# A change to a kernel

A Trainium2 kernel in Tile for eight cores. Each change is traced through the code before it is run; then its result is given, and at the end why.

## The inputs

From the reference program:

~~~python
D_MODEL = 1024
BATCH = 1
SEQ = 256
DEPTH = 2
DEC_BATCH = 1
DEC_SEQ = 256
PAST_LEN = 128
CHUNK = 128
A_GROUPS = 8
A_WIDTH = D_MODEL
A_GROUP_DIM = A_WIDTH // A_GROUPS
B_HEADS = 8
B_HEAD_DIM = D_MODEL // (2 * B_HEADS)
B_WIDTH = B_HEADS * 2 * B_HEAD_DIM
Q_BLOCK = 128
ATTN_SCALE = B_HEAD_DIM ** -0.5
N_BUCKETS = 32
MAX_DIST = 128
D_FF = 2816
CONV_W = 3
EPS = 1e-6
SPLITS = (A_WIDTH, 2 * A_WIDTH, 2 * A_WIDTH + B_WIDTH, 2 * A_WIDTH + 2 * B_WIDTH,
          2 * A_WIDTH + 3 * B_WIDTH, 2 * A_WIDTH + 3 * B_WIDTH + D_MODEL)
IN_COLS = 2 * A_WIDTH + 3 * B_WIDTH + 2 * D_MODEL
kernel_name = "hybrid_sgu_diffattn_encoder"
_drawn_inputs = setup_float32
def setup_float32(seed: int = 0) -> dict:
    key = jax.random.key(0)
    ks = jax.random.split(key, 20)
    f32 = jnp.float32
    nrm = lambda k, shape, scale: jax.random.normal(k, shape, f32) * scale
    return {
        "x_prompt": nrm(ks[0], (BATCH, SEQ, D_MODEL), 1.0),
        "x_sample": nrm(ks[1], (DEC_BATCH, DEC_SEQ, D_MODEL), 1.0),
        "rel_bias": nrm(ks[2], (N_BUCKETS, B_HEADS), 0.5),
        "g_mix": 1.0 + nrm(ks[3], (DEPTH, D_MODEL), 0.02),
        "w_in": nrm(ks[4], (DEPTH, D_MODEL, IN_COLS), D_MODEL ** -0.5),
        "sgu_g": 1.0 + nrm(ks[5], (DEPTH, A_WIDTH), 0.02),
        "sgu_w": nrm(ks[6], (DEPTH, A_GROUPS, CHUNK, CHUNK), 0.5 * CHUNK ** -0.5),
        "sgu_b": 1.0 + nrm(ks[7], (DEPTH, A_GROUPS, CHUNK), 0.1),
        "lam_qk": nrm(ks[8], (DEPTH, 4, B_HEAD_DIM), 0.1),
        "sub_g": 1.0 + nrm(ks[9], (DEPTH, 2 * B_HEAD_DIM), 0.02),
        "w_br": nrm(ks[10], (DEPTH, 2, A_WIDTH, D_MODEL), A_WIDTH ** -0.5),
        "w_out": nrm(ks[11], (DEPTH, D_MODEL, D_MODEL), D_MODEL ** -0.5),
        "g_ffn": 1.0 + nrm(ks[12], (DEPTH, D_MODEL), 0.02),
        "w_up": nrm(ks[13], (DEPTH, D_MODEL, 2 * D_FF), D_MODEL ** -0.5),
        "conv_w": nrm(ks[14], (DEPTH, CONV_W, 2 * D_FF), CONV_W ** -0.5),
        "conv_b": nrm(ks[15], (DEPTH, 2 * D_FF), 0.02),
        "w_down": nrm(ks[16], (DEPTH, D_FF, D_MODEL), D_FF ** -0.5),
        "g_final": 1.0 + nrm(ks[17], (D_MODEL,), 0.02),
    }
def setup_float32(seed=0):
    import zlib
    import numpy as np
    out = dict(_drawn_inputs(seed))
    spreads = {}
    factors = {'sgu_g': 8.0, 'sub_g': 5.281, 'g_ffn': 3.088, 'conv_b': 2.908, 'g_final': 2.869}
    for name, (base, spread) in spreads.items():
        noise = np.random.default_rng([zlib.crc32(name.encode()), seed]).standard_normal(out[name].shape)
        drawn = base * np.exp(spread * noise) if base else spread * noise
        out[name] = __import__('jax').numpy.asarray(drawn.astype(out[name].dtype))
    for name, factor in factors.items():
        out[name] = (out[name] * factor).astype(out[name].dtype)
    return out
def setup_inputs():
    return {k: jnp.asarray(v).astype(jnp.bfloat16) for k, v in setup_float32(0).items()}
~~~

## The kernel

This version passes the check below.

~~~python
import bisect
import math
from contextlib import ExitStack
import ml_dtypes
import numpy as np
import concourse.bass as bass
from concourse import mybir
ALL = [list(range(8))]
F32 = mybir.dt.float32
BF = mybir.dt.bfloat16
AF = mybir.ActivationFunctionType
OP = mybir.AluOpType
AX = mybir.AxisListType
C8 = ("core_a", "core_b", "hbm")
EPS = 1e-6
def input_shard_spec():
    return {
        "rel_bias": (None, C8),
        "sgu_g": (None, C8),
        "sgu_w": (None, C8, None, None),
        "sgu_b": (None, C8, None),
        "w_br": (None, None, None, C8),
        "w_out": (None, None, C8),
        "g_ffn": (None, C8),
        "w_down": (None, None, C8),
        "g_final": (C8,),
    }
def _bucket(rel):
    n = abs(rel)
    ret = 16 if rel > 0 else 0
    if n < 8:
        return ret + n
    for i, lim in enumerate((12, 16, 23, 32, 46, 64, 91)):
        if n < lim:
            return ret + 8 + i
    return ret + 15
def _tables():
    onehot = np.zeros((32, 511), np.float32)
    for j in range(511):
        onehot[_bucket(j - 255), j] = 1.0
    ident = np.eye(128, dtype=np.float32)
    both = np.concatenate([ident, ident[::-1]], axis=1)
    return onehot.astype(ml_dtypes.bfloat16), both.astype(ml_dtypes.bfloat16)
ENG = mybir.EngineType
MM = 0.131
class Op:
    def __init__(self, eng, dur, deps, fn, alloc, table, name):
        self.eng, self.dur, self.deps, self.fn = eng, dur, deps, fn
        self.alloc, self.table, self.name = alloc, table, name
        self.users, self.prio, self.start, self.end = [], 0.0, None, None
        self.last = None
        self.t = None
class Plan:
    LAT = {"PE": 0.2, "ACT": 0.16, "DVE": 0.1, "POOL": 0.08, "W": 0.75, "X": 0.45}
    BANKS = {"mm": 4, "at": 2, "sm": 2}
    def __init__(self):
        self.ops = []
    def add(self, eng, dur, deps, fn, alloc=None, table=None, name=""):
        deps = [d for d in deps if d is not None]
        op = Op(eng, dur, deps, fn, alloc, table, name)
        for d in deps:
            d.users.append(op)
        self.ops.append(op)
        return op
    def place(self):
        for op in reversed(self.ops):
            tail = max((u.prio for u in op.users), default=0.0)
            op.prio = op.dur + self.LAT[op.eng] + tail
        left = {op: len(op.deps) for op in self.ops}
        cand = [op for op in self.ops if not op.deps]
        free = dict.fromkeys(("PE", "ACT", "DVE", "POOL", "DMA"), 0.0)
        banks = {k: [0.0] * n for k, n in self.BANKS.items()}
        held = {}
        table = None
        order = []
        while cand:
            best = {}
            for op in cand:
                res = "DMA" if op.eng in "WX" else op.eng
                rdy = 0.0
                for d in op.deps:
                    same = d.eng == op.eng and op.eng == "PE"
                    rdy = max(rdy, d.end + (0.0 if same else self.LAT[d.eng]))
                if op.eng == "X":
                    rdy += 0.4
                elif op.eng == "W":
                    rdy += 1.4
                if op.alloc:
                    if not banks[op.alloc]:
                        continue
                    rdy = max(rdy, min(banks[op.alloc]))
                est = max(rdy, free[res])
                if op.table and table not in (None, op.table):
                    est += 1.0
                best.setdefault(res, []).append((est, op))
            if not best:
                raise RuntimeError("plan is stuck")
            res = min(best, key=lambda r: min(e for e, _ in best[r]))
            first = min(e for e, _ in best[res])
            est, op = max(((e, o) for e, o in best[res] if e <= first + 0.12), key=lambda eo: eo[1].prio)
            cand.remove(op)
            if op.alloc:
                b = banks[op.alloc]
                b.sort()
                i = max(bisect.bisect_right(b, est) - 1, 0)
                b.pop(i)
                held[op] = len(op.users)
            extra = 0.0
            if op.table:
                if table not in (None, op.table):
                    extra = 0.28
                table = op.table
            op.start = est
            op.end = est + op.dur + extra
            free[res] = op.end
            order.append(op)
            for d in set(op.deps):
                if d in held:
                    held[d] -= op.deps.count(d)
                    if held[d] == 0:
                        del held[d]
                        banks[d.alloc].append(max(u.end for u in d.users) + 0.15)
            for u in op.users:
                left[u] -= 1
                if left[u] == 0:
                    cand.append(u)
        assert len(order) == len(self.ops), "plan has a cycle"
        lead = {"W": 1.3, "X": 0.4}
        order.sort(key=lambda o: o.start - lead.get(o.eng, 0.0))
        return order
class Net:
    def __init__(self, tc, ins, outs, st):
        self.tc, self.nc, self.ins, self.outs = tc, tc.nc, ins, outs
        self.pool = st.enter_context(tc.tile_pool(name="keep", bufs=1))
        self.psum = st.enter_context(tc.tile_pool(name="psum", bufs=2, space=bass.MemoryType.PSUM))
        self.n = 0
        self.made = {}
        self.plan = Plan()
    def keep(self, shape, dt, name):
        return self.pool.tile(shape, dt, name=name)
    def tmp(self, shape, dt, name, bufs=1):
        return self.pool.tile(shape, dt, name=name, tag=name, bufs=bufs)
    def bank(self, tag, shape, dt=F32):
        return self.psum.tile(shape, dt, name=tag, tag=tag, bufs=Plan.BANKS[tag])
    def op(self, eng, dur, deps, fn, **kw):
        return self.plan.add(eng, dur, deps, fn, **kw)
    def load(self, dur, out, in_, deps=()):
        return self.op("W", dur, list(deps), lambda o: self.nc.sync.dma_start(out=out, in_=in_), name="load")
    def gather(self, dur, dst, src, deps):
        def go(o):
            cc = self.cc
            s = cc.sems[self.n]
            self.n += 1
            inc = cc.remote_dma_broadcast_einops(dst, src(), remote_sem=s, repeat="R p f -> S p R f")
            return cc.wait_inc(s, inc, acquire=[dst])
        return self.op("X", dur, deps, go, name="gather")
    def alloc(self):
        keep = self.keep
        mk = lambda sh, dt, nm: [keep(sh, dt, f"{nm}{b}") for b in range(2)]
        b0, b1, b2 = (mk([128, 8, 256], BF, f"ring{i}_") for i in range(3))
        self.ybuf, self.mbuf = [b0, b1], b2
        self.fbuf = [b0, b1, b2]
        self.xa = mk([128, 8, 256], BF, "xa")
        self.xb = mk([128, 8, 256], BF, "xb")
        self.xg0 = self.fin = self.xb
        self.ssa = [mk([128, 8, 2], F32, f"ssa{l}_") for l in range(2)]
        self.ssb = [mk([128, 8, 2], F32, f"ssb{l}_") for l in range(2)]
        self.ssv = [mk([128, 8, 2], F32, f"ssv{l}_") for l in range(2)]
        sh = []
        for g in (*self.fbuf, self.xa, self.xb, *self.ssa, *self.ssb, *self.ssv):
            sh += [t[:] for t in g]
        self.shared = sh
        self.x32 = mk([128, 256], F32, "x32_")
        self.qpad = mk([128, 2, 256], BF, "qpad")
        self.uppad = [[keep([128, 2, 258], BF, f"up{b}{i}") for i in range(3)] for b in range(2)]
        self.xtok = mk([128, 2, 1024], BF, "xtok")
        self.xown = mk([128, 2, 128], BF, "xown")
    def first_loads(self):
        nc, ins = self.nc, self.ins
        oh, ij = _tables()
        d_oh = nc.inline_tensor(oh, name="onehot_tab")
        d_ij = nc.inline_tensor(ij, name="ident_tab")
        self.oh_sb = self.keep([32, 511], BF, "oh")
        ij_sb = self.keep([128, 256], BF, "ij")
        self.ident, self.flip = ij_sb[:, 0:128], ij_sb[:, 128:256]
        self.g0 = self.keep([8, 128], BF, "g0row")
        names = ("x_prompt", "x_sample")
        xsrc = [ins[nm][0].rearrange("(c p) d -> p c d", p=128) for nm in names]
        def act(dur, out, in_):
            return self.op("W", dur, [], lambda o: nc.scalar.dma_start(out=out, in_=in_), name="first")
        self.l_x = [[None, None], [None, None]]
        self.l_x[0][0] = act(0.76, self.xtok[0][:, 0, :], xsrc[0][:, 0, :])
        self.l_ij = act(0.18, ij_sb[:], d_ij[:])
        self.l_x[0][1] = act(0.76, self.xtok[0][:, 1, :], xsrc[0][:, 1, :])
        self.l_g0 = act(0.02, self.g0[:], ins["g_mix"][0].rearrange("(k p) -> k p", p=128))
        for c in range(2):
            self.l_x[1][c] = act(0.76, self.xtok[1][:, c, :], xsrc[1][:, c, :])
        self.pid = pid = nc.sync.partition_id()
        self.weights(0)
        self.rb_sb = self.keep([32, 1], BF, "rbias")
        self.l_oh = [
            self.load(0.1, self.oh_sb[:], d_oh[:]),
            self.load(0.02, self.rb_sb[:], ins["rel_bias"][:, :]),
        ]
        own = bass.ds(pid * 128, 128)
        self.l_own = [self.load(0.36, self.xown[b][:], xsrc[b][:, :, own]) for b in range(2)]
        rows = self.rows = self.keep([8, 128], BF, "rows")
        self.l_rows = [
            self.load(0.01, rows[0:1, :], ins["g_mix"][1:2, own]),
            self.load(0.01, rows[1:3, :], ins["g_ffn"][:, :]),
            self.load(0.01, rows[3:5, :], ins["sgu_g"][:, :]),
            self.load(0.01, rows[5:7, :], ins["sub_g"][:, :]),
            self.load(0.01, rows[7:8, :], ins["g_final"][:].rearrange("(o c) -> o c", o=1)),
        ]
        self.crow = self.keep([16, 352], BF, "crow")
        self.l_crow = []
        for h in range(2):
            cols = bass.ds(pid * 352 + 2816 * h, 352)
            self.l_crow.append(
                self.load(0.01, self.crow[6 * h : 6 * h + 6, :], ins["conv_w"][:, :, cols].rearrange("l t c -> (l t) c"))
            )
            self.l_crow.append(self.load(0.01, self.crow[12 + 2 * h : 14 + 2 * h, :], ins["conv_b"][:, cols]))
        self.lamq = self.keep([128, 2, 4, 64], BF, "lamq")
        self.l_lam = self.load(
            0.36, self.lamq[:].rearrange("p l j d -> p (l j d)"),
            ins["lam_qk"][:, :, :].rearrange("l j d -> (l j d)").partition_broadcast(128),
        )
        self.sgub = self.keep([128, 2, 128], BF, "sgub")
        self.l_sgub = self.load(
            0.2, self.sgub[:].rearrange("p l t -> p (l t)"),
            ins["sgu_b"][:, 0, :].rearrange("l t -> (l t)").partition_broadcast(128),
        )
        self.sguw = self.keep([128, 2, 128], BF, "sguw")
        self.l_sguw = self.load(0.36, self.sguw[:], ins["sgu_w"][:, 0, :, :].rearrange("l t s -> t l s"))
        self.weights(1)
    def weights(self, l):
        keep, ins = self.keep, self.ins
        if l == 0:
            self.wv, self.wq, self.wbr, self.wo, self.wu, self.wd = [], [], [], [], [], []
            self.l_wv, self.l_wq, self.l_wbr, self.l_wo, self.l_wu, self.l_wd = [], [], [], [], [], []
        self.wv.append(keep([128, 8, 2, 128], BF, f"wv{l}"))
        self.wq.append([keep([128, 8, 128], BF, f"wq{l}_{j}") for j in range(5)])
        self.wbr.append(keep([128, 2, 8, 128], BF, f"wbr{l}"))
        self.wo.append(keep([128, 8, 128], BF, f"wo{l}"))
        self.wu.append(keep([128, 8, 2, 352], BF, f"wu{l}"))
        self.wd.append(keep([128, 8, 3, 128], BF, f"wd{l}"))
        src = ins["w_in"][l].rearrange("(k p) (j c) -> p k j c", p=128, c=1024)
        win = lambda dst, j: self.load(1.46, dst, src[:, :, j, bass.ds(self.pid * 128, 128)])
        self.l_wv.append([win(self.wv[l][:, :, i, :], j) for i, j in enumerate((1, 4))])
        self.l_wq.append([win(self.wq[l][i][:], j) for i, j in enumerate((2, 3, 0, 5, 6))])
        self.l_wbr.append([
            self.load(1.46, self.wbr[l][:, n, :, :], ins["w_br"][l, n].rearrange("(k p) c -> p k c", p=128))
            for n in range(2)
        ])
        self.l_wo.append(self.load(1.46, self.wo[l][:], ins["w_out"][l].rearrange("(k p) c -> p k c", p=128)))
        src2 = ins["w_up"][l].rearrange("(k p) (h c) -> p k h c", p=128, h=2)
        self.l_wu.append([
            self.load(1.0, self.wu[l][:, 4 * g : 4 * g + 4, h, :], src2[:, 4 * g : 4 * g + 4, h, bass.ds(self.pid * 352, 352)])
            for h in range(2) for g in range(2)
        ])
        src3 = ins["w_down"][l].rearrange("(r q) c -> q r c", q=352)
        self.l_wd.append([])
        for i in range(3):
            n = 128 if i < 2 else 96
            self.l_wd[l].append(self.load(1.46 * n / 128, self.wd[l][0:n, :, i, :], src3[128 * i : 128 * i + n, :, :]))
    def setup(self):
        nc, op = self.nc, self.op
        keep = self.keep
        self.ones = keep([128, 128], BF, "ones")
        nc.vector.memset(self.ones[:], 1.0)
        self.mhalf = keep([128, 2], F32, "mhalf")
        nc.gpsimd.memset(self.mhalf[:], -0.5)
        for b in range(2):
            nc.gpsimd.memset(self.qpad[b][:], 0.0)
            for i in range(3):
                nc.gpsimd.memset(self.uppad[b][i][:, :, 0:1], 0.0)
                nc.gpsimd.memset(self.uppad[b][i][:, :, 257:258], 0.0)
        self.g0c = keep([128, 8], F32, "g0c")
        self.cols = keep([128, 8], F32, "cols")
        self.conv = keep([128, 3, 16], F32, "convc")
        self.subg = keep([128, 2], F32, "subg")
        self.lam = keep([128, 2], F32, "lam")
        self.toep = keep([128, 384], BF, "toep")
        self.wst = keep([128, 2, 128], BF, "wst")
        hold = {}
        def tr(key, dst_shape, items):
            def go(o):
                hold[key] = self.bank("sm", dst_shape, BF)
                for dst, src, n in items(hold[key]):
                    r = nc.tensor.transpose(dst, src, self.ident[0:n, 0:n])
                return r
            return go
        p = op("PE", 0.1, [self.l_g0, self.l_ij], tr("g0", [128, 8], lambda t: [(t[:], self.g0[:], 8)]), alloc="sm")
        self.r_g0 = op("DVE", 0.1, [p], lambda o: nc.vector.tensor_copy(self.g0c[:], hold["g0"][:]))
        p = op("PE", 0.1, [*self.l_rows, self.l_ij], tr("rows", [128, 8], lambda t: [(t[:], self.rows[:], 8)]), alloc="sm")
        def cols(o):
            nc.vector.tensor_copy(self.cols[:], hold["rows"][:])
            for l in range(2):
                li = 0.8 - 0.6 * math.exp(-0.3 * l)
                r = nc.vector.tensor_scalar(
                    self.subg[:, l : l + 1], self.cols[:, 5 + l : 6 + l], 1.0 - li, None, op0=OP.mult
                )
            return r
        self.r_cols = op("DVE", 0.4, [p], cols)
        sizes = (128, 128, 96)
        p = op(
            "PE", 0.3, [*self.l_crow, self.l_ij],
            tr("conv", [128, 3, 16], lambda t: [
                (t[0:n, i, :], self.crow[:, 128 * i : 128 * i + n], 16) for i, n in enumerate(sizes)
            ]), alloc="sm",
        )
        def convc(o):
            for i, n in enumerate(sizes):
                r = nc.vector.tensor_copy(self.conv[0:n, i, :], hold["conv"][0:n, i, :])
            return r
        self.r_conv = op("DVE", 0.3, [p], convc)
        lexp = keep([128, 2, 2], F32, "lexp")
        lsum = keep([128, 4], F32, "lsum")
        def lam1(o):
            prod = keep([128, 2, 2, 64], F32, "lprod")
            nc.vector.tensor_tensor(prod[:], self.lamq[:, :, 0:4:2, :], self.lamq[:, :, 1:4:2, :], op=OP.mult)
            return nc.vector.tensor_reduce(lsum[:], prod[:].rearrange("p l j d -> p (l j) d"), axis=AX.X, op=OP.add)
        def lam2(o):
            for l in range(2):
                li = 0.8 - 0.6 * math.exp(-0.3 * l)
                d = keep([128, 1], F32, f"ld{l}")
                nc.vector.tensor_tensor(d[:], lexp[:, l, 1:2], lexp[:, l, 0:1], op=OP.subtract)
                r = nc.vector.tensor_scalar(self.lam[:, l : l + 1], d[:], -li, None, op0=OP.add)
            return r
        a = op("DVE", 0.8, [self.l_lam], lam1)
        a = op(
            "ACT", 0.2, [a],
            lambda o: nc.scalar.activation(lexp[:].rearrange("p l j -> p (l j)"), lsum[:], AF.Exp), table="exp",
        )
        self.r_lam = op("DVE", 0.5, [a], lam2)
        tb = keep([1, 512], BF, "tb")
        dt = nc.dram_tensor("bias_line", (1, 512), BF)
        def bias1(o):
            hold["b"] = self.bank("sm", [1, 511])
            return nc.tensor.matmul(hold["b"][:], self.rb_sb[:], self.oh_sb[:], start=True, stop=True)
        p = op("PE", 0.4, self.l_oh, bias1, alloc="sm")
        p = op("DVE", 0.6, [p], lambda o: nc.vector.tensor_copy(tb[:, 0:511], hold["b"][:]))
        p = self.load(0.02, dt[:, 0:511], tb[:, 0:511], [p])
        line = dt[:, :]
        self.r_toep = self.load(0.3, self.toep[:], bass.AP(line.tensor, 0, [[1, 128], [1, 384]]), [p])
        p = op(
            "PE", 0.2, [self.l_sguw, self.l_ij],
            tr("w", [128, 2, 128], lambda t: [(t[:, l, :], self.sguw[:, l, :], 128) for l in range(2)]), alloc="sm",
        )
        self.r_wst = op("DVE", 0.33, [p], lambda o: nc.vector.tensor_copy(self.wst[:], hold["w"][:]))
    def x_first(self, b):
        nc, op = self.nc, self.op
        xt = self.xtok[b]
        ss = self.tmp([128, 2], F32, f"ss0{b}")
        sq, xg = [], []
        for c in range(2):
            def square(o, c=c):
                junk = self.tmp([128, 1024], BF, "sqj")
                return nc.scalar.activation(junk[:], xt[:, c, :], AF.Square, accum_out=ss[:, c : c + 1])
            sq.append(op("ACT", 1.04, [self.l_x[b][c]], square))
            def flip(o, c=c):
                o.t = self.bank("mm", [128, 8, 128], BF)
                for k in range(8):
                    r = nc.tensor.transpose(o.t[:, k, :], xt[:, c, 128 * k : 128 * k + 128], self.ident)
                return r
            p = op("PE", 0.9, [self.l_x[b][c], self.l_ij], flip, alloc="mm")
            def scale(o, c=c, p=p):
                gb = self.g0c[:].unsqueeze(2).to_broadcast([128, 8, 128])
                return nc.vector.tensor_tensor(self.xg0[b][:, :, 128 * c : 128 * c + 128], p.t[:], gb, op=OP.mult)
            xg.append(op("DVE", 1.14, [p, self.r_g0], scale))
        def own(o):
            o.t = self.bank("mm", [128, 2, 128], BF)
            for c in range(2):
                r = nc.tensor.transpose(o.t[:, c, :], self.xown[b][:, c, :], self.ident)
            return r
        p = op("PE", 0.2, [self.l_own[b], self.l_ij], own, alloc="mm")
        x0 = op(
            "ACT", 0.28, [p],
            lambda o: nc.scalar.activation(self.x32[b][:].rearrange("p (c t) -> p c t", c=2), p.t[:], AF.Copy),
        )
        return dict(x=xg, ss=sq, ssap=ss, x32=x0)
    def power(self, deps, ms, name):
        r = self.tmp([128, 2], F32, name)
        o = self.op("POOL", 0.68, deps, lambda o: self.nc.gpsimd.tensor_tensor(r[:], ms[:], self.mhalf[:], op=OP.pow))
        return o, r
    def norm(self, b, key, deps, gathered, ssap=None, bcast=True):
        nc, op = self.nc, self.op
        ms = self.tmp([128, 2], F32, f"ms{b}{key}")
        def mean(o):
            s = ssap
            if s is None:
                s = self.tmp([128, 2], F32, f"s8{b}{key}")
                nc.vector.tensor_reduce(s[:], gathered[:].rearrange("p r c -> p c r"), axis=AX.X, op=OP.add)
            return nc.vector.tensor_scalar(ms[:], s[:], 1.0 / 1024, EPS, op0=OP.mult, op1=OP.add)
        o_ms = op("DVE", 0.28, deps, mean)
        o_r, r = self.power([o_ms], ms, f"r{b}{key}")
        if not bcast:
            return o_ms, ms, o_r, r, None, None
        dg = self.tmp([128, 2, 128], BF, f"dgr{b}")
        def diag(o):
            for c in range(2):
                i = nc.vector.tensor_scalar(dg[:, c, :], self.ident, r[:, c : c + 1], None, op0=OP.mult)
            return i
        o_d = op("DVE", 0.33, [o_r], diag)
        def spread(o):
            o.t = self.bank("sm", [128, 256])
            return nc.tensor.matmul(o.t[:], self.ones[:], dg[:].rearrange("p c t -> p (c t)"), start=True, stop=True)
        o_p = op("PE", MM, [o_d], spread, alloc="sm")
        rb = self.tmp([128, 256], F32, f"rb{b}{key}")
        o_rb = op("ACT", 0.264, [o_p], lambda o: nc.scalar.activation(rb[:], o_p.t[:], AF.Copy))
        return o_ms, ms, o_r, r, o_rb, rb
    def mms(self, deps, first, shape, items, tag="mm", parts=None):
        nc = self.nc
        def go(o):
            if first is None:
                o.t = self.bank(tag, shape)
            else:
                o.t = first.t
            for out, w, x, a, z in items(o.t):
                r = nc.tensor.matmul(out, w, x, start=a, stop=z)
            return r
        n = parts
        deps = list(deps) + ([first] if first is not None else [])
        return self.op("PE", n, deps, go, alloc=tag if first is None else None)
    def layer_mix(self, b, l, xin):
        nc, op = self.nc, self.op
        xg = self.xg0[b] if l == 0 else self.xb[b]
        xdeps = xin["x"]
        o_ms, ms, o_r, rt, o_rb, rb = self.norm(b, "m", xin["ss"], self.ssb[0][b], ssap=xin.get("ssap"))
        wv = self.wv[l]
        o_v = []
        for c in range(2):
            o_v.append(
                self.mms(
                    [*xdeps, *self.l_wv[l]], o_v[0] if o_v else None, [128, 2, 256],
                    lambda t, c=c: [
                        (t[:, c, :], xg[:, k, 128 * c : 128 * c + 128], wv[:, k, :, :].rearrange("p j c -> p (j c)"), k == 0, k == 7)
                        for k in range(8)
                    ], parts=8 * MM,
                )
            )
        ssv = self.tmp([128, 2], F32, f"ssvl{b}")
        vr = self.tmp([128, 2, 128], BF, f"vraw{b}")
        vb = self.tmp([128, 2, 128], BF, f"vb{b}")
        def squares(o):
            for c in range(2):
                junk = self.tmp([128, 128], BF, "sqv")
                r = nc.scalar.activation(junk[:], o_v[0].t[:, c, 0:128], AF.Square, accum_out=ssv[:, c : c + 1])
            return r
        o_sq = op("ACT", 0.5, o_v, squares)
        x_sv = self.gather(0.03, self.ssv[l][b][:], lambda: ssv[:], [o_sq])
        o_vr = op("DVE", 0.331, o_v, lambda o: nc.vector.tensor_copy(vr[:], o_v[0].t[:, :, 0:128]))
        def vscale(o):
            for c in range(2):
                r = nc.scalar.activation(vb[:, c, :], o_v[0].t[:, c, 128:256], AF.Copy, scale=rt[:, c : c + 1])
            return r
        o_vb = op("ACT", 0.5, [*o_v, o_r], vscale)
        def proj(js):
            first, outs = None, []
            for i, j in enumerate(js):
                o = self.mms(
                    [*xdeps, self.l_wq[l][j]], first, [128, 2, 256],
                    lambda t, i=i, j=j: [
                        (t[:, i, :], self.wq[l][j][:, k, :], xg[:, k, :], k == 0, k == 7) for k in range(8)
                    ], parts=8 * MM,
                )
                first = first or o
                outs.append(o)
            return outs
        o_qk = proj((0, 1))
        q, kk = self.qpad[b], self.tmp([128, 256], BF, f"kk{b}")
        def qscale(o):
            for m in range(2):
                sl = slice(64 * m, 64 * m + 64)
                r = nc.vector.scalar_tensor_tensor(
                    q[sl, m, :], o_qk[0].t[sl, 0, :], 0.125, rb[sl, :], op0=OP.mult, op1=OP.mult
                )
            return r
        o_q = op("DVE", 0.67, [o_qk[0], o_rb], qscale)
        o_k = op(
            "DVE", 0.335, [*o_qk, o_rb],
            lambda o: nc.vector.tensor_tensor(kk[:], o_qk[0].t[:, 1, :], rb[:], op=OP.mult),
        )
        o_u = proj((2,))
        u = self.tmp([128, 256], BF, f"u{b}")
        o_us = op(
            "DVE", 0.335, [*o_u, o_rb], lambda o: nc.vector.tensor_tensor(u[:], o_u[0].t[:, 0, :], rb[:], op=OP.mult)
        )
        o_g = proj((3, 4))
        gs = self.tmp([128, 2, 256], BF, f"gs{b}")
        tg = self.tmp([128, 2, 256], BF, f"tg{b}")
        o_gs = op(
            "DVE", 0.6, [*o_g, o_rb],
            lambda o: nc.vector.tensor_tensor(
                gs[:], o_g[0].t[:], rb[:].unsqueeze(1).to_broadcast([128, 2, 256]), op=OP.mult
            ),
        )
        o_tg = op("ACT", 0.52, [o_gs], lambda o: nc.scalar.activation(tg[:], gs[:], AF.Tanh, scale=0.5))
        mv = self.tmp([128, 2], F32, f"svm{b}")
        def vmean(o):
            e = self.tmp([128, 2], F32, f"sve{b}")
            s8 = self.tmp([128, 2], F32, f"sv8{b}")
            nc.vector.tensor_scalar(e[:], ms[:], EPS, None, op0=OP.mult)
            nc.vector.tensor_reduce(s8[:], self.ssv[l][b][:].rearrange("p r c -> p c r"), axis=AX.X, op=OP.add)
            return nc.vector.scalar_tensor_tensor(mv[:], s8[:], 1.0 / 1024, e[:], op0=OP.mult, op1=OP.add)
        o_mv = op("DVE", 0.4, [x_sv, o_ms], vmean)
        o_rv, rv = self.power([o_mv], mv, f"rv{b}")
        vn = self.tmp([128, 2, 128], BF, f"vn{b}")
        def vnorm(o):
            for c in range(2):
                r = nc.vector.tensor_scalar(vn[:, c, :], vr[:, c, :], rv[:, c : c + 1], None, op0=OP.mult)
            return r
        o_vn = op("DVE", 0.33, [o_rv, o_vr], vnorm)
        o_pm = self.mms(
            [o_vn, self.r_wst], None, [128, 2, 128],
            lambda t: [(t[:, c, :], vn[:, c, :], self.wst[:, l, :], True, True) for c in range(2)], tag="at", parts=MM,
        )
        st = self.tmp([128, 2, 128], BF, f"sgt{b}")
        o_st = op(
            "DVE", 0.396, [o_pm, self.r_cols, self.l_sgub],
            lambda o: nc.vector.scalar_tensor_tensor(
                st[:], o_pm.t[:], self.cols[:, 3 + l : 4 + l],
                self.sgub[:, l, :].unsqueeze(1).to_broadcast([128, 2, 128]), op0=OP.mult, op1=OP.add,
            ),
        )
        ya = self.tmp([128, 256], BF, f"yal{b}")
        o_ya = op(
            "DVE", 0.26, [o_st, o_us],
            lambda o: nc.vector.tensor_tensor(ya[:], st[:].rearrange("p c t -> p (c t)"), u[:], op=OP.mult),
        )
        x_ya = self.gather(1.46, self.ybuf[0][b][:], lambda: ya[:], [o_ya])
        o_e, o_dd, es, dds = [], [], [], []
        for blk in range(2):
            pl = self.mms(
                [o_q, o_k, self.r_toep], None, [128, 2, 256],
                lambda t, blk=blk: [
                    z for m in range(2) for z in (
                        (t[:, m, :], q[:, m, 128 * blk : 128 * blk + 128], kk[:], True, False),
                        (t[:, m, :], self.flip, self.toep[:, 128 * (1 - blk) : 128 * (1 - blk) + 256], False, True),
                    )
                ], tag="at", parts=4 * MM,
            )
            nm = self.tmp([128, 2], F32, f"nmax{b}{blk}")
            e = self.tmp([128, 2, 256], BF, f"e{b}{blk}")
            sm = self.tmp([128, 2], F32, f"esum{b}{blk}")
            dd = self.tmp([128, 2, 128], BF, f"dd{b}{blk}")
            o_m = op(
                "DVE", 0.6, [pl],
                lambda o, nm=nm, pl=pl: nc.vector.tensor_reduce(nm[:], pl.t[:], axis=AX.X, op=OP.max, negate=True),
            )
            def expo(o, nm=nm, pl=pl, e=e, sm=sm):
                for m in range(2):
                    r = nc.scalar.activation(
                        e[:, m, :], pl.t[:, m, :], AF.Exp, bias=nm[:, m : m + 1], accum_out=sm[:, m : m + 1]
                    )
                return r
            oe = op("ACT", 0.91, [o_m, pl], expo, table="exp")
            def diags(o, sm=sm, dd=dd, blk=blk):
                rs = self.tmp([128, 2], F32, f"ersum{b}{blk}")
                cl = self.tmp([128, 1], F32, f"cl{b}{blk}")
                nc.vector.reciprocal(rs[:], sm[:])
                nc.vector.tensor_scalar(cl[:], rs[:, 1:2], self.lam[:, l : l + 1], None, op0=OP.mult)
                nc.vector.tensor_scalar(dd[:, 0, :], self.ident, rs[:, 0:1], None, op0=OP.mult)
                return nc.vector.tensor_scalar(dd[:, 1, :], self.ident, cl[:], None, op0=OP.mult)
            o_dd.append(op("DVE", 0.75, [oe, self.r_lam], diags))
            o_e.append(oe)
            es.append(e)
            dds.append(dd)
        first, o_pa = None, []
        for blk in range(2):
            o = self.mms(
                [o_e[blk], o_dd[blk]], first, [128, 2, 256],
                lambda t, blk=blk: [
                    (t[:, kc, 128 * blk : 128 * blk + 128], es[blk][:, m, 128 * kc : 128 * kc + 128], dds[blk][:, m, :], m == 0, m == 1)
                    for kc in range(2) for m in range(2)
                ], tag="at", parts=2 * MM,
            )
            first = first or o
            o_pa.append(o)
        at = self.tmp([128, 2, 256], BF, f"attnT{b}")
        o_at = op("ACT", 0.48, o_pa, lambda o: nc.scalar.activation(at[:], o_pa[0].t[:], AF.Copy))
        o_po = self.mms(
            [o_at, o_vb], None, [128, 2, 128],
            lambda t: [
                (t[:, blk, :], at[:, kc, 128 * blk : 128 * blk + 128], vb[:, kc, :], kc == 0, kc == 1)
                for blk in range(2) for kc in range(2)
            ], tag="at", parts=2 * MM,
        )
        ob = self.tmp([128, 2, 128], BF, f"ob{b}")
        so = self.tmp([128, 2], F32, f"so{b}")
        mo = self.tmp([128, 2], F32, f"mo{b}")
        o_ob = op("DVE", 0.331, [o_po], lambda o: nc.vector.tensor_copy(ob[:], o_po.t[:]))
        def osq(o):
            for blk in range(2):
                junk = self.tmp([128, 128], BF, "sqo")
                r = nc.scalar.activation(junk[:], o_po.t[:, blk, :], AF.Square, accum_out=so[:, blk : blk + 1])
            return r
        o_os = op("ACT", 0.5, [o_po], osq)
        o_mo = op(
            "DVE", 0.07, [o_os],
            lambda o: nc.vector.tensor_scalar(mo[:], so[:], 1.0 / 128, EPS, op0=OP.mult, op1=OP.add),
        )
        o_ro, ro = self.power([o_mo], mo, f"ro{b}")
        dgo = self.tmp([128, 2, 128], BF, f"dgo{b}")
        def odiag(o):
            for blk in range(2):
                r = nc.vector.tensor_scalar(dgo[:, blk, :], self.ident, ro[:, blk : blk + 1], None, op0=OP.mult)
            return r
        o_dg = op("DVE", 0.33, [o_ro], odiag)
        o_pt = self.mms(
            [o_dg, o_ob], None, [128, 256],
            lambda t: [(t[:, 128 * c : 128 * c + 128], ob[:, c, :], dgo[:, c, :], True, True) for c in range(2)],
            tag="at", parts=MM,
        )
        yb = self.tmp([128, 256], BF, f"ybl{b}")
        o_yb = op(
            "ACT", 0.36, [o_pt, self.r_cols],
            lambda o: nc.scalar.activation(yb[:], o_pt.t[:], AF.Copy, scale=self.subg[:, l : l + 1]),
        )
        x_yb = self.gather(1.46, self.ybuf[1][b][:], lambda: yb[:], [o_yb])
        first, o_br = None, []
        for n, xd in enumerate((x_ya, x_yb)):
            o = self.mms(
                [xd, self.l_wbr[l][n]], first, [128, 2, 256],
                lambda t, n=n: [
                    (t[:, n, :], self.wbr[l][:, n, k, :], self.ybuf[n][b][:, k, :], k == 0, k == 7) for k in range(8)
                ], parts=8 * MM,
            )
            first = first or o
            o_br.append(o)
        m2 = self.tmp([128, 2, 256], BF, f"m2{b}")
        mg = self.tmp([128, 256], BF, f"mgl{b}")
        o_m2 = [
            op(
                "DVE", 0.396, [o_br[n], o_br[0], o_tg],
                lambda o, n=n: nc.vector.scalar_tensor_tensor(
                    m2[:, n, :], tg[:, n, :], 1.0, o_br[0].t[:, n, :], op0=OP.add, op1=OP.mult
                ),
            )
            for n in range(2)
        ]
        o_mg = op(
            "DVE", 0.2, o_m2, lambda o: nc.vector.tensor_tensor(mg[:], m2[:, 0, :], m2[:, 1, :], op=OP.add)
        )
        x_mg = self.gather(1.46, self.mbuf[b][:], lambda: mg[:], [o_mg])
        o_po2 = self.mms(
            [x_mg, self.l_wo[l]], None, [128, 256],
            lambda t: [(t[:], self.wo[l][:, k, :], self.mbuf[b][:, k, :], k == 0, k == 7) for k in range(8)],
            parts=8 * MM,
        )
        x = self.x32[b]
        o_x = op(
            "DVE", 0.396, [o_po2, xin["x32"]],
            lambda o: nc.vector.scalar_tensor_tensor(x[:], o_po2.t[:], 0.5, x[:], op0=OP.mult, op1=OP.add),
        )
        x_x, x_ss, _, _ = self.send_x(b, o_x, 1 + l, self.xa[b][:], self.ssa[l][b][:])
        return dict(x=[x_x], ss=[x_ss], x32=o_x)
    def send_x(self, b, o_x, gcol, dst, ssdst):
        nc, op = self.nc, self.op
        xs = self.tmp([128, 256], BF, f"xsend{b}")
        sq = self.tmp([128, 256], BF, f"xsq{b}")
        ssl = self.tmp([128, 2], F32, f"ssl{b}")
        o_xs = op(
            "ACT", 0.31, [o_x, self.r_cols],
            lambda o: nc.scalar.activation(xs[:], self.x32[b][:], AF.Copy, scale=self.cols[:, gcol : gcol + 1]),
        )
        x_x = None
        if dst is not None:
            x_x = self.gather(1.46, dst, lambda: xs[:], [o_xs])
        o_sq = op("ACT", 0.31, [o_x], lambda o: nc.scalar.activation(sq[:], self.x32[b][:], AF.Square))
        o_p = self.mms(
            [o_sq], None, [128, 2],
            lambda t: [
                (t[:, c : c + 1], sq[:, 128 * c : 128 * c + 128], self.ones[:, 0:1], True, True) for c in range(2)
            ], tag="sm", parts=0.1,
        )
        o_s = op("DVE", 0.07, [o_p], lambda o: nc.vector.tensor_copy(ssl[:], o_p.t[:]))
        x_ss = self.gather(0.03, ssdst, lambda: ssl[:], [o_s])
        return x_x, x_ss, o_xs, xs
    def layer_ffn(self, b, l, xin):
        nc, op = self.nc, self.op
        _, _, _, _, o_rb, rb = self.norm(b, "f", xin["ss"], self.ssa[l][b])
        xg = self.xa[b]
        x_f = []
        for i in range(3):
            n = 128 if i < 2 else 96
            first, o_u = None, []
            for h in range(2):
                o = self.mms(
                    [*xin["x"], *self.l_wu[l][2 * h : 2 * h + 2]], first, [128, 2, 256],
                    lambda t, h=h, i=i, n=n: [
                        (t[0:n, h, :], self.wu[l][:, k, h, 128 * i : 128 * i + n], xg[:, k, :], k == 0, k == 7)
                        for k in range(8)
                    ], parts=8 * MM,
                )
                first = first or o
                o_u.append(o)
            up = self.uppad[b][i]
            c1 = self.tmp([128, 2, 256], BF, f"cv{b}", 2)
            t0 = self.tmp([128, 2, 256], BF, f"t0{b}", 2)
            t2 = self.tmp([128, 2, 256], BF, f"t2{b}", 2)
            ge = self.tmp([128, 256], BF, f"ge{b}", 2)
            gf = self.tmp([128, 256], BF, f"gf{b}", 3)
            o_up = op(
                "DVE", 0.6, [*o_u, o_rb],
                lambda o, n=n, up=up, f=first: nc.vector.tensor_tensor(
                    up[0:n, :, 1:257], f.t[0:n], rb[0:n].unsqueeze(1).to_broadcast([n, 2, 256]), op=OP.mult
                ),
            )
            col = lambda j, n=n, i=i: self.conv[0:n, i, j : j + 1]
            def mid(o, n=n, up=up, c1=c1, col=col):
                for h in range(2):
                    r = nc.scalar.activation(
                        c1[0:n, h, :], up[0:n, h, 1:257], AF.Identity, scale=col(6 * h + 3 * l + 1), bias=col(12 + 2 * h + l)
                    )
                return r
            def taps(o, n=n, up=up, t0=t0, t2=t2, col=col):
                for h in range(2):
                    nc.vector.tensor_scalar(t0[0:n, h, :], up[0:n, h, 0:256], col(6 * h + 3 * l), None, op0=OP.mult)
                    nc.vector.tensor_scalar(t2[0:n, h, :], up[0:n, h, 2:258], col(6 * h + 3 * l + 2), None, op0=OP.mult)
                return nc.vector.tensor_tensor(t0[0:n], t0[0:n], t2[0:n], op=OP.add)
            o_mid = op("ACT", 0.62, [o_up, self.r_conv], mid)
            o_tap = op("DVE", 0.9, [o_up, self.r_conv], taps)
            o_cv = op(
                "DVE", 0.35, [o_mid, o_tap],
                lambda o, n=n, t0=t0, c1=c1: nc.vector.tensor_tensor(t0[0:n], t0[0:n], c1[0:n], op=OP.add),
            )
            o_ge = op(
                "ACT", 0.31, [o_cv],
                lambda o, n=n, t0=t0, ge=ge: nc.scalar.activation(ge[0:n], t0[0:n, 0, :], AF.Gelu_apprx_tanh),
                table="gelu",
            )
            o_gf = op(
                "DVE", 0.2, [o_ge],
                lambda o, n=n, t0=t0, ge=ge, gf=gf: nc.vector.tensor_tensor(gf[0:n], ge[0:n], t0[0:n, 1, :], op=OP.mult),
            )
            x_f.append(self.gather(1.46 * n / 128, self.fbuf[i][b][0:n], lambda n=n, gf=gf: gf[0:n], [o_gf]))
        first, o_d = None, []
        for i in range(3):
            n = 128 if i < 2 else 96
            o = self.mms(
                [x_f[i], self.l_wd[l][i]], first, [128, 256],
                lambda t, i=i, n=n: [
                    (t[:], self.wd[l][0:n, k, i, :], self.fbuf[i][b][0:n, k, :], i == 0 and k == 0, i == 2 and k == 7)
                    for k in range(8)
                ], parts=8 * MM,
            )
            if first is not None:
                o.deps.append(o_d[-1])
                o_d[-1].users.append(o)
            first = first or o
            o_d.append(o)
        x = self.x32[b]
        o_x = op(
            "DVE", 0.335, [*o_d, xin["x32"]],
            lambda o: nc.vector.tensor_tensor(x[:], o_d[0].t[:], x[:], op=OP.add),
        )
        if l == 0:
            x_x, x_ss, _, _ = self.send_x(b, o_x, 0, self.xb[b][:], self.ssb[l][b][:])
            return dict(x=[x_x], ss=[x_ss], x32=o_x)
        _, x_ss, o_xs, xs = self.send_x(b, o_x, 7, None, self.ssb[l][b][:])
        def flip(o):
            o.t = self.bank("mm", [128, 256], BF)
            for c in range(2):
                r = nc.tensor.transpose(o.t[:, 128 * c : 128 * c + 128], xs[:, 128 * c : 128 * c + 128], self.ident)
            return r
        o_t = op("PE", 0.2, [o_xs], flip, alloc="mm")
        xt = self.tmp([128, 256], BF, f"xfin{b}")
        o_xt = op("DVE", 0.331, [o_t], lambda o: nc.vector.tensor_copy(xt[:], o_t.t[:]))
        x_t = self.gather(1.46, self.fin[b][:], lambda: xt[:], [o_xt])
        _, _, o_r, r, _, _ = self.norm(b, "o", [x_ss], self.ssb[1][b], bcast=False)
        ov = self.outs[b][0].rearrange("(c p) d -> p c d", p=128)
        for c in range(2):
            ot = self.tmp([128, 8, 128], BF, f"ofin{b}{c}")
            def scale(o, c=c, ot=ot):
                src = self.fin[b][:, :, 128 * c : 128 * c + 128]
                if c == 0:
                    return nc.vector.tensor_scalar(ot[:], src, r[:, c : c + 1], None, op0=OP.mult)
                return nc.scalar.activation(ot[:], src, AF.Copy, scale=r[:, c : c + 1])
            o_s = op("DVE" if c == 0 else "ACT", 0.4 if c == 0 else 1.0, [x_t, o_r], scale)
            self.op(
                "W", 0.75, [o_s],
                lambda o, c=c, ot=ot: nc.sync.dma_start(out=ov[:, c, :], in_=ot[:].rearrange("p r d -> p (r d)")),
                name="store",
            )
        return None
    def emit(self):
        order = self.plan.place()
        tc = self.tc
        info = mybir.DependencyInfo(mybir.DependencyClass.Sync, mybir.DependencyReason.DATA)
        comp = sorted(
            (o for o in order if o.eng in ("PE", "DVE", "ACT")), key=lambda o: o.end
        )
        ends = [o.end for o in comp]
        for o in order:
            r = o.fn(o)
            o.last = r
            if o.eng == "W" and o.name == "load" and o.start > 14.0:
                i = bisect.bisect_right(ends, o.start - 1.4) - 1
                while i >= 0 and comp[i].last is None:
                    i -= 1
                if i >= 0:
                    tc.add_manual_dep(r.ins, comp[i].last.ins.name, info, reason="paced load")
def kernel(tc, ins, outs):
    with ExitStack() as st:
        net = Net(tc, ins, outs, st)
        net.alloc()
        net.first_loads()
        net.setup()
        for b in range(2):
            v = net.x_first(b)
            for l in range(2):
                v = net.layer_mix(b, l, v)
                v = net.layer_ffn(b, l, v)
        with tc.collective(replica_groups=ALL, shared_outs=net.shared, sems=46) as cc:
            net.cc = cc
            with tc.manual_schedule(engines={ENG.PE, ENG.DVE, ENG.Activation, ENG.Pool, ENG.SP}):
                net.emit()
~~~

## The check

Each version is built for the chip and then run in the instruction-level simulator with its race detector on. The run must end, and the outputs must be finite and agree with the reference within bounds. A version can fail by a data race, a semaphore race, a deadlock, NaN or inf, wrong values, a read of memory that it has not written, or a refusal by the build. The simulator fills memory that was never written with NaN and refuses most reads of bytes that still belong to an earlier tile. Tile gives a tile its slot at its first write; tiles of one tag take their slots in the order in which the code first writes them, while other ready work may be reordered; a deadlock over slots is found when the kernel is built.

## Change 1, to the kernel above

~~~diff
--- before.py
+++ after.py
@@ -22,7 +22,7 @@
         "w_br": (None, None, None, C8),
         "w_out": (None, None, C8),
         "g_ffn": (None, C8),
-        "w_down": (None, None, C8),
+        "w_down": (None, C8, None),
         "g_final": (C8,),
     }
 def _bucket(rel):
@@ -146,12 +146,13 @@
         return self.plan.add(eng, dur, deps, fn, **kw)
     def load(self, dur, out, in_, deps=()):
         return self.op("W", dur, list(deps), lambda o: self.nc.sync.dma_start(out=out, in_=in_), name="load")
-    def gather(self, dur, dst, src, deps):
+    def gather(self, dur, dst, src, deps, swap=False):
+        how = {"rearrange": "R p S f -> S p R f"} if swap else {"repeat": "R p f -> S p R f"}
         def go(o):
             cc = self.cc
             s = cc.sems[self.n]
             self.n += 1
-            inc = cc.remote_dma_broadcast_einops(dst, src(), remote_sem=s, repeat="R p f -> S p R f")
+            inc = cc.remote_dma_broadcast_einops(dst, src(), remote_sem=s, **how)
             return cc.wait_inc(s, inc, acquire=[dst])
         return self.op("X", dur, deps, go, name="gather")
     def alloc(self):
@@ -159,7 +160,7 @@
         mk = lambda sh, dt, nm: [keep(sh, dt, f"{nm}{b}") for b in range(2)]
         b0, b1, b2 = (mk([128, 8, 256], BF, f"ring{i}_") for i in range(3))
         self.ybuf, self.mbuf = [b0, b1], b2
-        self.fbuf = [b0, b1, b2]
+        self.fbuf = b0
         self.xa = mk([128, 8, 256], BF, "xa")
         self.xb = mk([128, 8, 256], BF, "xb")
         self.xg0 = self.fin = self.xb
@@ -167,13 +168,14 @@
         self.ssb = [mk([128, 8, 2], F32, f"ssb{l}_") for l in range(2)]
         self.ssv = [mk([128, 8, 2], F32, f"ssv{l}_") for l in range(2)]
         sh = []
-        for g in (*self.fbuf, self.xa, self.xb, *self.ssa, *self.ssb, *self.ssv):
+        for g in (*self.ybuf, self.mbuf, self.xa, self.xb, *self.ssa, *self.ssb, *self.ssv):
             sh += [t[:] for t in g]
         self.shared = sh
         self.x32 = mk([128, 256], F32, "x32_")
         self.qpad = mk([128, 2, 256], BF, "qpad")
         self.uppad = [[keep([128, 2, 258], BF, f"up{b}{i}") for i in range(3)] for b in range(2)]
         self.xtok = mk([128, 2, 1024], BF, "xtok")
+        self.part = [t[:].rearrange("p c (s f) -> p (c s) f", f=256) for t in self.xtok]
         self.xown = mk([128, 2, 128], BF, "xown")
     def first_loads(self):
         nc, ins = self.nc, self.ins
@@ -243,7 +245,7 @@
         self.wbr.append(keep([128, 2, 8, 128], BF, f"wbr{l}"))
         self.wo.append(keep([128, 8, 128], BF, f"wo{l}"))
         self.wu.append(keep([128, 8, 2, 352], BF, f"wu{l}"))
-        self.wd.append(keep([128, 8, 3, 128], BF, f"wd{l}"))
+        self.wd.append(keep([128, 3, 1024], BF, f"wd{l}"))
         src = ins["w_in"][l].rearrange("(k p) (j c) -> p k j c", p=128, c=1024)
         win = lambda dst, j: self.load(1.46, dst, src[:, :, j, bass.ds(self.pid * 128, 128)])
         self.l_wv.append([win(self.wv[l][:, :, i, :], j) for i, j in enumerate((1, 4))])
@@ -258,11 +260,10 @@
             self.load(1.0, self.wu[l][:, 4 * g : 4 * g + 4, h, :], src2[:, 4 * g : 4 * g + 4, h, bass.ds(self.pid * 352, 352)])
             for h in range(2) for g in range(2)
         ])
-        src3 = ins["w_down"][l].rearrange("(r q) c -> q r c", q=352)
         self.l_wd.append([])
         for i in range(3):
             n = 128 if i < 2 else 96
-            self.l_wd[l].append(self.load(1.46 * n / 128, self.wd[l][0:n, :, i, :], src3[128 * i : 128 * i + n, :, :]))
+            self.l_wd[l].append(self.load(0.73 * n / 128, self.wd[l][0:n, i, :], ins["w_down"][l][128 * i : 128 * i + n, :]))
     def setup(self):
         nc, op = self.nc, self.op
         keep = self.keep
@@ -681,7 +682,7 @@
         nc, op = self.nc, self.op
         _, _, _, _, o_rb, rb = self.norm(b, "f", xin["ss"], self.ssa[l][b])
         xg = self.xa[b]
-        x_f = []
+        gfs, o_gfs = [], []
         for i in range(3):
             n = 128 if i < 2 else 96
             first, o_u = None, []
@@ -734,26 +735,31 @@
                 "DVE", 0.2, [o_ge],
                 lambda o, n=n, t0=t0, ge=ge, gf=gf: nc.vector.tensor_tensor(gf[0:n], ge[0:n], t0[0:n, 1, :], op=OP.mult),
             )
-            x_f.append(self.gather(1.46 * n / 128, self.fbuf[i][b][0:n], lambda n=n, gf=gf: gf[0:n], [o_gf]))
-        first, o_d = None, []
-        for i in range(3):
-            n = 128 if i < 2 else 96
-            o = self.mms(
-                [x_f[i], self.l_wd[l][i]], first, [128, 256],
-                lambda t, i=i, n=n: [
-                    (t[:], self.wd[l][0:n, k, i, :], self.fbuf[i][b][0:n, k, :], i == 0 and k == 0, i == 2 and k == 7)
-                    for k in range(8)
-                ], parts=8 * MM,
-            )
-            if first is not None:
-                o.deps.append(o_d[-1])
-                o_d[-1].users.append(o)
-            first = first or o
-            o_d.append(o)
+            gfs.append(gf)
+            o_gfs.append(o_gf)
+        part, o_ev = self.part[b], []
+        for j in range(4):
+            o_d = self.mms(
+                [*o_gfs, *self.l_wd[l]], None, [128, 2, 256],
+                lambda t, j=j: [
+                    (t[:, h, :], self.wd[l][0:n, i, 128 * (2 * j + h) : 128 * (2 * j + h) + 128], gfs[i][0:n], i == 0, i == 2)
+                    for h in range(2) for i, n in enumerate((128, 128, 96))
+                ], parts=6 * MM,
+            )
+            def evac(o, j=j, o_d=o_d):
+                if j % 2 == 0:
+                    return nc.scalar.activation(part[:, 2 * j : 2 * j + 2, :], o_d.t[:], AF.Copy)
+                return nc.vector.tensor_copy(part[:, 2 * j : 2 * j + 2, :], o_d.t[:])
+            o_ev.append(op("DVE" if j % 2 else "ACT", 0.6 if j % 2 else 0.5, [o_d], evac))
+        x_f = self.gather(1.46, self.fbuf[b][:], lambda: part, o_ev, swap=True)
+        o_d = self.mms(
+            [x_f, self.l_ij], None, [128, 256],
+            lambda t: [(t[:], self.ident, self.fbuf[b][:, k, :], k == 0, k == 7) for k in range(8)], parts=8 * MM,
+        )
         x = self.x32[b]
         o_x = op(
-            "DVE", 0.335, [*o_d, xin["x32"]],
-            lambda o: nc.vector.tensor_tensor(x[:], o_d[0].t[:], x[:], op=OP.add),
+            "DVE", 0.335, [o_d, xin["x32"]],
+            lambda o: nc.vector.tensor_tensor(x[:], o_d.t[:], x[:], op=OP.add),
         )
         if l == 0:
             x_x, x_ss, _, _ = self.send_x(b, o_x, 0, self.xb[b][:], self.ssb[l][b][:])
@@ -812,7 +818,7 @@
             for l in range(2):
                 v = net.layer_mix(b, l, v)
                 v = net.layer_ffn(b, l, v)
-        with tc.collective(replica_groups=ALL, shared_outs=net.shared, sems=46) as cc:
+        with tc.collective(replica_groups=ALL, shared_outs=net.shared, sems=38) as cc:
             net.cc = cc
             with tc.manual_schedule(engines={ENG.PE, ENG.DVE, ENG.Activation, ENG.Pool, ENG.SP}):
                 net.emit()
~~~

### Trace

1. Hunks in order.
 - Shard spec: `w_down` goes from column shards to row shards, 2816/8 = 352 rows of 1024 per core.
 - `gather` gains `swap`, which passes `rearrange="R p S f -> S p R f"` in place of `repeat`.
 - `self.fbuf` shrinks from three rings to `b0`; `shared` is rebuilt from `ybuf` and `mbuf`; `self.part` is a [128, 8, 256] view of `xtok`.
 - `wd` becomes [128, 3, 1024], with three new loads per layer.
 - `layer_ffn`: three gathers and a 24-matmul down projection become four PSUM tiles (tag "mm") of partial products, four copies into `part`, one swap gather into `b0`, and eight identity matmuls.
 - `sems` goes from 46 to 38.

2. Loads of `wd`. `ins["w_down"][l][128 * i : 128 * i + n, :]` takes rows 0–127, 128–255 and 256–351 of a [352, 1024] shard. The destination `self.wd[l][0:n, i, :]` is [n, 1024], so the shapes agree and 128+128+96 = 352 covers the shard. Bytes per partition: 3*1024 elements against 8*3*128 = 3072, so there is no growth. Rows 96–127 of slice 2 are never written; the matmul reads `[0:n, i, ...]` with n = 96 there, so they are not read either.

3. Does the row shard match the activations? `wu` loads columns `bass.ds(self.pid * 352, 352)` in each half, so core r's `gf` tiles hold hidden rows 352r to 352r+351. The old `"(r q) c -> q r c", q=352` paired gathered rank r with the same rows. The rank order of a C8 shard is also what `w_out` relies on when it meets `own = bass.ds(pid * 128, 128)`. The pairing holds.

4. Partial matmuls. For j = 0: h = 0 uses weight columns 0–127, h = 1 uses 128–255; j = 1 uses 256–511; j = 3 uses 768–1023. Each is lhsT [n, 128] with rhs `gfs[i][0:n]` [n, 256], output [128, 256]. The tile [128, 2, 256] F32 is 2048 bytes, exactly one bank. Does the h = 1 start damage h = 0? The Trainium skill's PSUM page says a first matmul clears the has_written bits of the whole bank but not the data. The loop has h outermost, so h = 0 has finished i = 0, 1, 2 before h = 1 starts. Nothing accumulates onto h = 0 afterwards.

5. Closures. The matmul lambda binds `j=j`; `evac` binds `j=j, o_d=o_d`. The later `lambda o: ... o_d.t[:], x[:]` reads `o_d` late, and its last assignment is the identity-sum op, which is the one wanted. `gfs` and `l` belong to one call of `layer_ffn`. `part` is an AP already, so `lambda: part` returns the same kind of object as `ya[:]`.

6. Lifetime of `gf`. Previously each gather freed its tile; now all three stay live until the fourth partial matmul. The tag has `f"gf{b}", 3`, three slots for three live tiles. Layer 1's first `gf` needs a layer 0 slot, whose readers lie ahead of layer 0's gather and so far earlier. No tile of a layer waits for its own successor. `t0`, `cv` and `ge` have two slots with unchanged users. Their third tile needs `o_gf` of the first piece on DVE before `taps` of the third. With pieces about 16*0.131 = 2.1 µs apart on PE and roughly 3.3 µs from `up` to `gf`, piece 0's `gf` at about 5.4 precedes piece 2's taps at about 7. A delayed gelu from the table term could erode that margin, but the lines for this chain are unaltered; the exact new order cannot be formed by hand, so a small risk stays.

7. "mm" banks. `place` gives each `o_d` one of four; its only user is `evac`, and the bank returns after that. The final `o_d` has one user, `o_x`. The former `first` bank was held across three gathers; the new tiles are held only until a copy. The scheduler's `held` count equals `len(op.users)` = 1 in each case. The hand-made `o.deps.append` edge disappears with its chain, and each accumulation now sits inside one op.

8. Evacuation. j = 0, 2 go through ScalarE `AF.Copy`, j = 1, 3 through `tensor_copy`; both may read PSUM and write bf16 into SBUF. Slices `2j : 2j+2` cover 0–7, so all of `part` is written before the gather, which lists all four in `o_ev`. The view `"p c (s f) -> p (c s) f"` has c stride 1024 and s stride 256, 4*256 = 1024, so the merge is uniform.

9. Is `xtok` dead when overwritten? Its readers are `square` and `flip` in `x_first`. The squares feed `ss` and the norm, the flips feed `xg` and all projections; the FFN of layer 0 follows from both. In layer 1 `part` is overwritten while layer 0's send could be reading it? Layer 1's `gf` needs layer 1's `xa` from every core, and each of those sends comes after that core consumed layer 0's `x_f`, hence after this core's slice arrived. The order exists across cores, and locally the tile is tracked.

10. Remote writes into `b0`. A peer's layer 0 swap follows its receipt of this core's `xa`, sent after `o_x`, `o_po2`, `x_mg`, `o_mg`, and so after the branch matmuls that read `ybuf[0]`. In layer 1 a peer's `ya` into `b0` follows its receipt of `xb`, sent after this core's identity sum read `fbuf[b]`. At layer 1's FFN the first argument repeats. `b1` and `b2` have fewer writers than before: layer 1's `yb` and `mg` are ordered by the same `xb` exchange. `fin` = `xb`: a peer's final `x_t` follows this core's layer 1 `xa`, which follows every projection reading `xb`. No unordered pair appears.

11. Swap semantics. With `repeat`, core S receives [p, R, f] from every R's [p, f]. With `rearrange`, core R's [p, S, f] delivers slice S to core S at position R. `fbuf[b]` is [128, 8, 256] and fully written. Slice S holds output features 128S to 128S+127, and `x32` on core S holds exactly those. The identity matmuls sum k = 0..7 with start at 0 and stop at 7; `ident` is guarded by `self.l_ij`. The method's body is not printed, so acceptance of `rearrange` cannot be confirmed.

12. Semaphores. Mix uses sv, ya, yb, mg, x, ss = 6; FFN now uses one swap plus two (x and ss in layer 0, ss and `x_t` in layer 1) = 3. 9 per layer and batch, 36 in all, under 38. Formerly 11*4 = 44 under 46. Each gather takes a fresh index and waits for the returned `inc`. All cores run one order.

13. Rounding. Eight partial sums are stored as bf16 and added in fp32 PSUM. Each adds a relative error near 2^-9, the scale of the bf16 roundings already used for `gf` and `xs`. Wrong values from this are unlikely.

14. Weighing. No certain fault was met. The riskiest new access is the swap gather from `part` into `b0`, closed by `o_ev` on the sending side and by the `xa`/`xb` exchanges on the receiving side. What remains is the unseen `rearrange` path and a shifted schedule over the two-slot tags. The forecast is a pass.

Verdict before the run: it passes the check (chance of passing: 80 in 100).

### Result

The version deadlocked.

~~~text
concourse.bass_interp.DeadlockException: Deadlock detected!
Tile cv0_246 (needed by I-1096, InstActivation from kernel.py::714) is waiting for a slot of tag 'cv0' (without tag= or offset=, a tile's tag is its name) of pool 'keep' (bufs=2); all of that tag's slots are held by cv0_236, cv0_241.
Tile t00_247 (needed by I-1127, InstTensorScalarPtr from kernel.py::720) is waiting for a slot of tag 't00' (without tag= or offset=, a tile's tag is its name) of pool 'keep' (bufs=2); all of that tag's slots are held by t00_237, t00_242.
If the tiles on a line above must be live at the same time, raise bufs= for their tag or give some of them another tag.
Core 0, ins I-1097, InstActivation from kernel.py::714 deadlocked waiting for instruction I-1096, InstActivation from kernel.py::714 to start in instruction I-1097
Core 0, ins I-1103, InstActivation from kernel.py::714 deadlocked waiting for instruction I-1097, InstActivation from kernel.py::714 to start in instruction I-1103
Core 0, ins I-1128, InstTensorScalarPtr from kernel.py::721 deadlocked waiting for instruction I-1127, InstTensorScalarPtr from kernel.py::720 to start in instruction I-1128
Core 0, ins I-1129, InstTensorScalarPtr from kernel.py::720 deadlocked waiting for instruction I-1128, InstTensorScalarPtr from kernel.py::721 to start in instruction I-1129
Core 0, ins I-1130, InstTensorScalarPtr from kernel.py::721 deadlocked waiting for instruction I-1129, InstTensorScalarPtr from kernel.py::720 to start in instruction I-1130
Core 0, ins I-1131, InstTensorTensor from kernel.py::722 deadlocked waiting for instruction I-1129, InstTensorScalarPtr from kernel.py::720 to complete in instruction I-1131
Core 0, ins I-1131, InstTensorTensor from kernel.py::722 deadlocked waiting for instruction I-1128, InstTensorScalarPtr from kernel.py::721 to complete in instruction I-1131
[cut]
~~~

## Trying a fix

The message names the third tiles of two-slot tags: cv0_246, first written by `mid`, and t00_247, first written by `taps`. The holders cv0_236 and t00_237 are piece 0's. Step 6 saw this risk but spaced the pieces by 2.1 µs. With the chained down projection gone, all pieces have equal tails in `place`, so each h = 0 matmul outranks every h = 1 matmul. The h = 1 matmuls then finish about 1.05 µs apart, and `up` and `taps` outrank `cv`. By the planned durations DVE likely gets taps(1), taps(2), then cv(0). taps(2) needs t00_237, freed only after gf(0), behind it on DVE; mid(2) needs cv(0) too. The plan must put piece 2 behind gf(0). Two dependencies do that without space, while third slots would cost 4 KiB per partition in a nearly full SBUF.

~~~diff
--- before.py
+++ after.py
@@ -721,6 +721,7 @@
                     nc.vector.tensor_scalar(t2[0:n, h, :], up[0:n, h, 2:258], col(6 * h + 3 * l + 2), None, op0=OP.mult)
                 return nc.vector.tensor_tensor(t0[0:n], t0[0:n], t2[0:n], op=OP.add)
-            o_mid = op("ACT", 0.62, [o_up, self.r_conv], mid)
-            o_tap = op("DVE", 0.9, [o_up, self.r_conv], taps)
+            reuse = o_gfs[0:1] if i == 2 else []
+            o_mid = op("ACT", 0.62, [o_up, self.r_conv, *reuse], mid)
+            o_tap = op("DVE", 0.9, [o_up, self.r_conv, *reuse], taps)
             o_cv = op(
                 "DVE", 0.35, [o_mid, o_tap],
~~~

Piece 2's first writes of `cv` and `t0` now start after gf(0) in the plan, so their slots are free without waiting on anything behind them; `ge` is covered through `o_cv`, and `t2` is released inside `taps`. No space or PSUM bank is added. The plan's order shifts elsewhere, and the swap gather and the bf16 partial sums, hidden so far by the deadlock, have yet to run. A pass is likely. Chance of passing: 83 in 100.

The patched version passed the check.

The pass confirms that ordering piece 2 behind gf(0) removes the deadlock, and that the swap gather builds and the values stay within bounds. It does not show the failing order itself or a run on a chip. The patch cures the fault for the check. The edge on `mid` asks for more than its slot, which `o_cv` of piece 0 frees. `ge`, still at two slots, is covered only through `o_cv`.

## Why change 1 failed

The deciding rule comes from the message and the stated Tile behaviour: a slot passes on when its holder's last use is done, so in a hand-ordered plan that use must not itself come after whatever waits for the slot, in its engine's order or through a dependency. `place` models PSUM banks and no SBUF slots. Before the change, the gather per piece and the chained down matmuls gave earlier pieces longer tails, which likely kept the order safe without stating it.

On a chip. The build stops while the instructions are being ordered, so no program exists and nothing reaches a chip.

The trace in hindsight. Step 6 failed. It reached the right tags, then closed on "piece 0's `gf` at about 5.4 precedes piece 2's taps at about 7". That used durations alone and tested only one release, `gf` against `taps`. For `cv` the release is `o_cv` of piece 0, not its `gf`. The spacing of 2.1 µs also took PE to finish both halves of a piece before it starts the next, which `place` does not enforce. The step left out the other batch's work on the same engines, and never asked whether `place` knows about slots. The code answers: `if op.alloc:` covers banks only, and among ops whose estimates lie within 0.12 of the earliest, the highest `prio` wins. "The lines for this chain are unaltered" was the weak support: the successors had changed, and `prio` is built from successors. Three pieces against two slots per tag would have shown that safety rested on an order the change had just altered; the exact new order still needs `place` to be run.

"No tile of a layer waits for its own successor" holds for `gf` with three slots, not for `cv` and `t0` with two. Step 14 listed the "shifted schedule over the two-slot tags" but ranked it as residue. The 36 gathers against 38 sems in step 12 recount correctly, and the patched version ran with them. Step 7's "held across three gathers" is one too many, without effect here: the old `first` took its bank only after `x_f[0]`, so two gathers could remain.

To carry over. When a change moves the consumer of a chain in a hand-ordered plan whose planner counts PSUM banks but not SBUF slots, compare pieces in flight with `bufs` for every tag of that chain, since altered priorities can reorder lines that were not edited. Where pieces outnumber slots and nothing else fixes the order, give the plan the edge from the slot's last use to its next first write.
